# A change to a kernel

A Trainium2 kernel in raw Bass. Each change is traced through the code before it is run; then its result is given, and at the end why.

## The inputs

From the reference program:

~~~python
D_MODEL = 1024
BATCH = 1
SEQ = 128
DEPTH = 2
DEC_BATCH = 1
DEC_SEQ = 256
PAST_LEN = 128
GRID_W = 64
HEAD_DIM = 64
NA_HEADS = 6
NA_WIN_ROWS = 8
NA_WIN_COLS = 16
RET_HEADS = 6
RET_CHUNK = 128
DIFF_HEADS = 4
DIFF_D = 32
DIFF_DV = 64
NA_W = NA_HEADS * HEAD_DIM
RET_W = RET_HEADS * HEAD_DIM
DIFF_W = DIFF_HEADS * DIFF_DV
MIX_W = NA_W + RET_W + DIFF_W
IN_SPLITS = (NA_W, NA_W, NA_W, RET_W, RET_W, RET_W, RET_W, DIFF_W, DIFF_W, DIFF_W)
IN_COLS = sum(IN_SPLITS)
N_GROUPS = 4
EXPERTS_PER_GROUP = 8
N_EXPERTS = N_GROUPS * EXPERTS_PER_GROUP
TOP_K_IN_GROUP = 2
EXPERT_FF = 256
Q_BLOCK = 128
ROPE_BASE = 10000.0
LN_EPS = 1e-5
NEG_INF = -1e30
ALPHA = (2.0 * DEPTH) ** 0.25
BETA = (8.0 * DEPTH) ** -0.25
kernel_name = 'hybrid_na_retention_diffattn_hmoe_flow_step'
~~~

The reference program's inputs, by name, type and shape:

~~~text
x_prompt: float32 [1, 128, 1024]
x_sample: float32 [1, 256, 1024]
c: float32 [1, 1024]
cache_na_k: float32 [1, 2, 128, 6, 64]
cache_na_v: float32 [1, 2, 128, 6, 64]
state_ret: float32 [1, 2, 2, 6, 64, 64]
cache_diff_k: float32 [1, 2, 128, 4, 64]
cache_diff_v: float32 [1, 2, 128, 4, 64]
c_ctx: float32 [1024]
w_mod: float32 [2, 1024, 6144]
b_mod: float32 [2, 6144]
w_in: float32 [2, 1024, 3456]
na_rel_bias: float32 [2, 6, 15, 31]
ret_decay: float32 [2, 2, 6]
ret_gn_w: float32 [2, 384]
ret_gn_b: float32 [2, 384]
diff_lambda: float32 [2, 4, 32]
diff_norm_w: float32 [2, 256]
w_out: float32 [2, 1024, 1024]
ln1_w: float32 [2, 1024]
ln1_b: float32 [2, 1024]
router_group: float32 [2, 1024, 4]
router_expert: float32 [2, 1024, 32]
exp_w_gate: float32 [2, 32, 1024, 256]
exp_w_up: float32 [2, 32, 1024, 256]
exp_w_down: float32 [2, 32, 256, 1024]
ln2_w: float32 [2, 1024]
ln2_b: float32 [2, 1024]
~~~

## The kernel

This version passes the check below. Parts that the changes do not touch are left out, as marked.

~~~python
import math
from collections import deque
from contextlib import ExitStack
import numpy as np
import concourse.bass as bass
from concourse import mybir
F32 = mybir.dt.float32
I32 = mybir.dt.int32
U32 = mybir.dt.uint32
ALU = mybir.AluOpType
ACT = mybir.ActivationFunctionType
AX = mybir.AxisListType
P = 128
D = 1024
DEPTH = 2
CTX = 128
LAT = 256
TOKENS = CTX + LAT
TILES = TOKENS // P
CH = D // P
# ... lines 21 to 36 left out
ROPE_BASE = 10000.0
LN_EPS = 1e-5
NEG_INF = -1e30
ALPHA = (2.0 * DEPTH) ** 0.25
NA_SCALE = HD ** -0.5
RET_SCALE = HD ** -0.5
DIFF_SCALE = DIFF_D ** -0.5
SLOTS = 64
ROUNDS_MAX = TOKENS // SLOTS
PAIRS = EXPERTS // 2
GPAIRS = PER_GROUP // 2
ITEMS_MAX = 16
assert 2 * TOKENS // (SLOTS + 1) <= ITEMS_MAX
OVER_CODES = (ROUNDS_MAX - 1) * PAIRS
ROWS = 1 + 2 * TOKENS
RING = 12
UNIT = 2048
UCOL = UNIT // CH
MOD_W = UNIT
MOD_BLOCKS = 6 * D // MOD_W
WIN_D = [(2688, 256), (2944, 256), (3200, 256)]
WIN_N = [(0, 256), (256, 256), (512, 256), (768, 256), (1024, 128)]
WIN_R = [(1536, 256), (1792, 256), (2048, 256), (2304, 256), (2560, 128), (1152, 256), (1408, 128)]
WIN = WIN_D + WIN_N + WIN_R
assert sum(w for _, w in WIN) == IN_COLS
# ... lines 62 to 69 left out
NKT = NQT + 3 * TOKENS
RQT = NKT + 3 * 512
RKT = RQT + 3 * TOKENS
DQT = RKT + 3 * TOKENS
DKT = DQT + 2 * TOKENS
# ... lines 75 to 77 left out
EB_D, PT_D = RQT, RQT + 4 * TOKENS
EB_N = (DQT, RQT)
PT_N = (DQT + 2 * TOKENS, RQT + 2 * TOKENS)
SQ_D = DQT + 4 * TOKENS
# ... lines 82 to 98 left out
K_COS = K_IOTA + SLOTS
# ... lines 100 to 115 left out
def shape_constants():
# ... lines 117 to 123 left out
    k[:, K_IOTA:K_IOTA + SLOTS] = np.arange(SLOTS)
# ... lines 125 to 128 left out
        for a, at in enumerate((pos // GRID_W, pos % GRID_W)):
# ... lines 130 to 147 left out
    k[:, K_THR:K_THR + ROUNDS_MAX] = SLOTS * np.arange(ROUNDS_MAX)
# ... lines 149 to 165 left out
def front_order():
# ... lines 167 to 196 left out
    assert len(beside) == N_DIFF
    beside += [("pN", u, t) for u in range(8, 13) for t in range(TILES)]
    each = [1] * N_DIFF + [2] * 6 + [1] * 3
    assert len(beside) == sum(each) and len(each) == N_ATT
# ... lines 201 to 257 left out
def places_of_loads():
    spots, items, count = {}, [], [0] * PLACES
    free = deque((p, None) for p in range(RING))
    for l in range(DEPTH):
# ... lines 262 to 266 left out
            place, before = free.popleft()
            count[place] += unit[0] != "rows"
            spots[l, unit] = (place, count[place], before)
        left = [(spots[l, u][0], (l, u)) for u in gone if spots[l, u][0] < RING]
        assert len(left) == RING
        items.append(left[:PAIR_UNITS])
        free = deque(left[PAIR_UNITS:] + [(p, (l, ("item", m))) for m, (p, _) in enumerate(items[l])])
    return spots, items
SPOT, ITEM_SPOT = places_of_loads()
# ... lines 276 to 281 stand in the diff
    c = WIN[u][0]
    return c - 2 * NA_W if c < 3 * NA_W else c - 3 * NA_W
class Signal:
    def __init__(self, sem, step, start):
        self.sem, self.step, self.start = sem, step, start
    def at(self, i, k):
        return i * self.step + (k + self.start)
class Chain:
    def __init__(self, eng, signal, i):
        self.eng, self.links, self.i, self.n = eng, signal, i, 0
    def link(self, ins, wait=lambda eng, signal, value: eng.wait_ge(signal.sem, value)):
# ... lines 293 to 295 left out
def build(nc, x_prompt, x_sample, c, cache_na_k, cache_na_v, state_ret, cache_diff_k, cache_diff_v, c_ctx,
# ... lines 297 to 301 left out
    h2d = nc.dram_tensor("token_rows", (1 + TOKENS, D), F32).ap()
    modd = nc.dram_tensor("mod_rows", (DEPTH, MOD_BLOCKS - 1, 2, MOD_W), F32).ap()
    toeplitz = nc.dram_tensor("toeplitz", (DEPTH, 2, GRID_W, NA_HEADS * 6 * GRID_W), F32).ap()
    with ExitStack() as ctx:
        def sb(name, shape, dt=F32):
            return ctx.enter_context(nc.sbuf_tensor(name, shape, dt))
        def signal(name, step=0, start=0):
            s = Signal(ctx.enter_context(nc.semaphore(name)), step, start)
            if start:
                started.append(s)
            return s
        started = []
        ring = sb("ring", [P, RING, UNIT])
        arena = sb("arena", [P, ARENA])
# ... lines 316 to 346 left out
        items = sb("items", [1, DEPTH * ITEMS_MAX], I32)
        ps = ctx.enter_context(nc.psum_tensor("ps", [P, 8, 512], F32))
        ident = kc[:, K_ID:K_ID + P]
        ones = kc[:, K_ONE:K_ONE + P]
        def at(base, *dims):
            n = math.prod(dims)
            v = arena[:, base:base + n]
            if len(dims) == 2:
                return v.rearrange("p (a b) -> p a b", a=dims[0])
            if len(dims) == 3:
                return v.rearrange("p (a b c) -> p a b c", a=dims[0], b=dims[1])
            return v
        hT = at(HT, CH, TOKENS)
        nqT, nkT = at(NQT, 3, TOKENS), at(NKT, 3, 512)
        rqT, rkT = at(RQT, 3, TOKENS), at(RKT, 3, TOKENS)
        dqT, dkT = at(DQT, 2, TOKENS), at(DKT, 2, 512)
# ... lines 363 to 370 left out
        eb_d, pT_d = [at(EB_D + 768 * i, 2, TOKENS) for i in range(2)], [at(PT_D + TOKENS * i, 3, P) for i in range(2)]
        eb_n, pT_n = [at(i, 2, TOKENS) for i in EB_N], [at(i, 2, TOKENS) for i in PT_N]
        sq_d, sq_r = at(SQ_D, DIFF_W), at(WORK, RET_W)
        mixT = at(MIXT, CH, TOKENS)
# ... lines 375 to 379 left out
        h2, h2T = at(H2, TILES, D), at(H2T, CH, TOKENS)
        xr = [at(XR + D * i, D) for i in range(2)]
        xgT = [at(XGT + D * i, CH, P) for i in range(2)]
        gsel = at(GSEL, TILES, PER_GROUP, SLOTS)
        osel = at(GSEL, TILES, 2, SLOTS)
# ... lines 385 to 389 left out
        def route(*dims):
            v = at(ROUTE + route.used, *dims)
            route.used += math.prod(dims)
            assert ROUTE + route.used <= YB
# ... lines 394 to 400 left out
        oidxu = route(2).bitcast(U32)
# ... lines 402 to 410 left out
        before = route(TILES, EXPERTS)
# ... lines 412 to 414 left out
        found = route(ITEMS_MAX)
        later = route(ITEMS_MAX)
        steps = route(ITEMS_MAX, ROUNDS_MAX - 2)
        shift = route(ITEMS_MAX)
        n_items = route(1)
        iotar = route(SLOTS)
# ... lines 421 to 475 left out
        n_steps = len(IDX_STEPS)
        gsel_ready = signal("gsel_ready", n_steps - 1)
        idx_ready, idx_link, idx_known = signal("idx_ready", n_steps), signal("idx_link", n_steps), signal("idx_known", n_steps)
        xt_ready = signal("xt_ready", 2 * PAIRS)
        xt_act, xt_dve = signal("xt_act", PAIRS), signal("xt_dve", PAIRS)
        gate_ready, up_ready = signal("gate_ready", PAIRS, start=1), signal("up_ready", PAIRS, start=1)
        silu_done, hid_ready = signal("silu_done", PAIRS), signal("hid_ready", PAIRS, start=1)
        hidT_ready, hidT_copied = signal("hidT_ready", PAIRS), signal("hidT_copied", PAIRS, start=1)
# ... lines 484 to 489 stand in the diff
        o_gate, o_up = signal("o_gate", 1, start=1), signal("o_up", 1, start=1)
        o_silu, o_hid = signal("o_silu", 1), signal("o_hid", 1)
        o_hidT, o_hidT_copied = signal("o_hidT", 1), signal("o_hidT_copied", 1)
        o_down = signal("o_down", 1, start=1)
        o_act, o_dve = signal("o_act", 1, start=1), signal("o_dve", 1, start=1)
        o_out, o_stored = signal("o_out", 16), signal("o_stored", 1, start=1)
        var2, rstd2, ln2_done = signal("var2", TILES), signal("rstd2", TILES), signal("ln2_done", TILES)
        combined = signal("combined", TILES)
        dve_link = signal("dve_link", DVE_LINKS)
        pool_link = signal("pool_link", POOL_LINKS)
        passed = signal("passed")
        block = ctx.enter_context(nc.Block())
        def wait_alone(eng, signal, value):
            eng.wait_ge(signal.sem, value)
            eng.sem_inc(passed.sem, 1)
        def items_before(eng, l):
            return eng.value_load(ocount[0:1, bass.ds(l, 1)], min_val=0, max_val=DEPTH * ITEMS_MAX)
        def item_place(l, o0, i):
            rel = nc.s_assert_within(i - o0, 0, ITEMS_MAX - 1,
                                     skip_runtime_bounds_check_because="i runs from o0, at most ITEMS_MAX further")
            return rel
        def item_pair(eng, l, rel):
            return eng.value_load(items[0:1, bass.ds(l * ITEMS_MAX + rel, 1)], min_val=0, max_val=PAIRS - 1)
        def place_of(l, unit):
            return places_of_unit[SPOT[l, unit][0]]
        def full(eng, l, unit):
            place, nth, _ = SPOT[l, unit]
            eng.wait_ge(ring_full[place].sem, 16 * nth)
        def wait_released(eng, l, unit):
            kind, *what = unit
            if kind == "early":
# ... lines 521 to 549 left out
        def _(sp):
            for s in started:
                sp.sem_inc(s.sem, 1)
# ... lines 553 to 578 left out
            def small_loads(l):
# ... lines 580 to 584 left out
                one = bass.ds(l, 1)
# ... lines 586 to 601 left out
                assert n[0] == N_SMALL, n
            def bias_loads(l):
                if l:
                    sp.wait_ge(ln2_done.sem, ln2_done.at(l - 1, TILES))
                one = bass.ds(l, 1)
# ... lines 607 to 630 left out
            def expert_unit(l, e, kind):
                w = (exp_w_gate, exp_w_up, exp_w_down)[kind]
                src = w.rearrange("l e (p c) n -> (l e) p (c n)", p=P)[bass.ds(l * EXPERTS + e, 1)]
                return src.rearrange("o p n -> (o p) n")
            def load_item(l, o0, i):
                p = item_pair(sp, l, item_place(l, o0, i))
# ... lines 637 to 644 left out
            for l in range(DEPTH):
# ... lines 646 to 673 left out
                o1 = items_before(sp, l + 1)
                o0 = items_before(sp, l)
                with sp.If(o1 > o0):
                    with sp.Fori(o0, o1) as i:
                        load_item(l, o0, i)
# ... lines 679 to 686 left out
        def _(pe):
# ... lines 688 to 721 left out
            def front_job(l, j):
# ... lines 723 to 738 left out
                elif kind == "pT":
                    c = (0 if what < 9 else 1152 - 9 * P) + what * P - WIN[where][0]
                    w = unit(l, name)[:, :, c:c + P]
                    for ch in range(CH):
                        mm = pe.matmul(out[:, 0:TOKENS], w[:, ch, :], hT[:, ch, :],
# ... lines 744 to 851 left out
            def values(l, u):
# ... lines 853 to 858 left out
                if kind == "na":
                    if u + 1 < N_ATT:
                        pe.wait_ge(probs_ready.sem, probs_ready.at(l, u + 2))
                    for i in range(keys_of(t) // P):
                        for w in range(2):
# ... lines 864 to 866 left out
                            mm = pe.matmul(ps[half(w), values_bank(u), TOKENS:512], v, pT_n[u % 2][:, w, i * P:(i + 1) * P],
                                           start=(i == 0), stop=(i == keys_of(t) // P - 1))
                else:
# ... lines 870 to 872 left out
                    for i, v in enumerate(vs):
                        mm = pe.matmul(ps[:, 4 + u % 2, TOKENS:TOKENS + HD], pT_d[u % 2][:, i, :], v,
# ... lines 875 to 947 left out
            def places_of(l, k):
                a, b = IDX_STEPS[k]
                pe.wait_ge(gsel_ready.sem, gsel_ready.at(l, k))
                if a >= GPAIRS:
                    pe.wait_ge(xt_dve.sem, xt_dve.at(l, a - 1))
# ... lines 953 to 955 left out
                        mm = pe.matmul(ps[:, IDX_BANK[k], 2 * e:2 * e + 4],
                                       gsel[:, j, e:e + 2, :].rearrange("p e s -> p (e s)"),
                                       tab[:, j, i, :], start=(j == 0), stop=(j == TILES - 1))
                mm.then_inc(idx_ready.sem, 1)
            def turn_half(src, b):
                for k in range(4):
                    mm = pe.transpose(ps[:, 7, k * P:(k + 1) * P], src[:, 4 * b + k::CH], ident)
                return mm
            def rows_T(l, i, b):
# ... lines 965 to 970 stand in the diff
                    pe.wait_ge(xt_act.sem, xt_act.at(l, i + 1))
                turn_half(xr[i % 2], b).then_inc(xt_ready.sem, 1)
            def hidden(l, i, kind):
                if kind == 0:
                    pe.wait_ge(xt_act.sem, xt_act.at(l, i + 1))
                    pe.wait_ge(xt_dve.sem, xt_dve.at(l, i + 1))
                    if i >= 2:
                        pe.wait_ge(hid_ready.sem, hid_ready.at(l, i - 1))
                for w in range(2):
                    full(pe, l, ("pair", i, kind, w))
                for ch in range(CH):
                    for w in range(2):
                        weights = place_of(l, ("pair", i, kind, w))
                        mm = pe.matmul(ps[64 * w:64 * w + 64, 2 * (i % 2) + kind, 0:FF],
                                       xgT[i % 2][:, ch, w * SLOTS:(w + 1) * SLOTS],
# ... lines 986 to 994 left out
            def down(l, i):
                pe.wait_ge(hidT_copied.sem, hidT_copied.at(l, i + 1))
                pe.wait_ge(row_act.sem, row_act.at(l, i))
                pe.wait_ge(row_dve.sem, row_dve.at(l, i))
                for w in range(2):
                    full(pe, l, ("pair", i, 2, w))
                for n in range(2):
                    for j in range(2):
                        for w in range(2):
                            weights = place_of(l, ("pair", i, 2, w))
                            mm = pe.matmul(ps[64 * w:64 * w + 64, 5 + n, :],
                                           hidT[i % 2][:, j, 64 * w:64 * w + 64],
                                           weights[:, j * D + n * 512:j * D + (n + 1) * 512],
                                           start=(j == 0), stop=(j == 1))
                mm.then_inc(down_ready.sem, 1)
            def experts(l):
                places_of(l, 1)
                rows_T(l, 0, 0)
                rows_T(l, 0, 1)
                for i in range(PAIRS):
# ... lines 1015 to 1043 stand in the diff
                        pe.wait_ge(o_full[2 * kind + w].sem, o_full[2 * kind + w].at(i, 16))
                    for ch in range(CH):
                        for w in range(2):
                            mm = pe.matmul(ps[64 * w:64 * w + 64, kind, 0:FF],
                                           xgT[0][:, ch, w * SLOTS:(w + 1) * SLOTS],
                                           ring[:, ITEM_SPOT[l][2 * kind + w][0], ch * FF:(ch + 1) * FF],
                                           start=(ch == 0), stop=(ch == CH - 1))
                    mm.then_inc(done.sem, 1)
                pe.wait_ge(o_hid.sem, o_hid.at(i, 1))
                pe.wait_ge(hidT_copied.sem, hidT_copied.at(l, PAIRS))
                for j in range(2):
                    mm = pe.transpose(ps[:, 4, j * P:(j + 1) * P], hid[0][:, j::2], ident)
                mm.then_inc(o_hidT.sem, 1)
                pe.wait_ge(o_hidT_copied.sem, o_hidT_copied.at(i, 1))
                pe.wait_ge(row_act.sem, row_act.at(l, PAIRS))
                pe.wait_ge(row_dve.sem, row_dve.at(l, PAIRS))
                pe.wait_ge(o_act.sem, o_act.at(i, 0))
                pe.wait_ge(o_dve.sem, o_dve.at(i, 0))
                for w in range(2):
                    pe.wait_ge(o_full[4 + w].sem, o_full[4 + w].at(i, 16))
                for n in range(2):
                    for j in range(2):
                        for w in range(2):
                            mm = pe.matmul(ps[64 * w:64 * w + 64, 5 + n, :], hidT[0][:, j, 64 * w:64 * w + 64],
                                           ring[:, ITEM_SPOT[l][4 + w][0], j * D + n * 512:j * D + (n + 1) * 512],
                                           start=(j == 0), stop=(j == 1))
                mm.then_inc(o_down.sem, 1)
            for l in range(DEPTH):
                pe.wait_ge(row_act.sem, row_act.at(l, 0))
                pe.wait_ge(row_dve.sem, row_dve.at(l, 0))
                for kind, i in FRONT:
                    if l == 0 and kind == "job" and i == JOB_NO["pN", 0, 0]:
                        early_mods(0, 0, CH)
                        early_columns(0)
                    if kind == "job":
                        front_job(l, i)
                    elif kind == "att":
                        if i < N_ATT:
                            scores(l, i)
# ... lines 1083 to 1109 left out
                    early_columns(l + 1)
                rank_products(l, 1, True)
                rank_products(l, 1, False)
                rank_products(l, 2, True)
                first_places(l, (0, 1))
                rank_products(l, 2, False)
                first_places(l, (2,))
                totals(l)
                experts(l)
# ... lines 1119 to 1127 stand in the diff
                pe.wait_ge(o_dve.sem, o_dve.at(o1, 0))
        def drain_to(kind, what, where):
            if kind == "pT":
                dst = nqT[:, what, :] if what < 3 else nkT[:, what - 3, 0:TOKENS] if what < 6 else rqT[:, what - 9, :]
                return TOKENS, dst
            if kind == "pN":
                c0, w = col_of_win(what), WIN[what][1]
                return w, pn[:, where, c0:c0 + w]
            if kind == "nkc":
                return NA_W, nkc
            if kind == "ck":
                return NA_W, nkT[:, :, TOKENS:512]
            if kind == "cdk":
                return DIFF_W, dkT[:, :, TOKENS:512]
            return TOKENS, {"rkT": rkT, "dqT": dqT, "dkT": dkT}[kind][:, what, 0:TOKENS]
# ... lines 1143 to 1148 left out
        def _(act):
# ... lines 1150 to 1173 left out
            def drain_job(l, j):
# ... lines 1175 to 1179 left out
                if kind == "mod":
                    act.activation(modrow_l[what - 1], bank, ACT.Copy).then_inc(job_act.sem, 1)
# ... lines 1182 to 1190 left out
                else:
                    n, dst = drain_to(kind, what, where)
                    act.activation(dst, job_view(j, n, dst), ACT.Copy, scale=RET_SCALE if kind == "rkT" else 1.0)\
                        .then_inc(job_act.sem, 1)
            def early_rows(l):
                act.wait_ge(early_ready.sem, early_ready.at(l, CH))
                act.activation(modrow_e, ps[:, 1, :], ACT.Copy).then_inc(early_done.sem, 1)
            def early_columns(l):
                act.wait_ge(early_ready.sem, early_ready.at(l, CH + 1))
                cols = ps[:, 1, 0:4 * CH].rearrange("p (c s k) -> p s c k", s=2, k=2)
                act.activation(modc[:, 0], cols[:, 0], ACT.Copy)
# ... lines 1202 to 1221 left out
            def copy_probs_T(l, u):
# ... lines 1223 to 1231 left out
                act.activation(dst, src, ACT.Copy).then_inc(probsT_copied.sem, 1)
# ... lines 1233 to 1237 left out
            def copy_rows_T(l, i):
                act.wait_ge(xt_ready.sem, xt_ready.at(l, 2 * i + 1))
                act.activation(xgT[i % 2][:, 0:4, :].rearrange("p a b -> p (a b)"), ps[:, 7, :], ACT.Copy)\
                    .then_inc(xt_act.sem, 1)
            def silu(l, i):
                act.wait_ge(gate_ready.sem, gate_ready.at(l, i + 1))
                act.activation(sil[i % 2], ps[:, 2 * (i % 2), 0:FF], ACT.Silu).then_inc(silu_done.sem, 1)
            def copy_hidden_T(l, i):
                act.wait_ge(hidT_ready.sem, hidT_ready.at(l, i + 1))
                act.activation(hidT[i % 2].rearrange("p a b -> p (a b)"), ps[:, 4, 0:2 * P], ACT.Copy)\
                    .then_inc(hidT_copied.sem, 1)
            def rows_half(l, i):
                act.wait_ge(down_ready.sem, down_ready.at(l, i + 1))
# ... lines 1251 to 1260 stand in the diff
                act.activation(hidT[0].rearrange("p a b -> p (a b)"), ps[:, 4, 0:2 * P], ACT.Copy)\
                    .then_inc(o_hidT_copied.sem, 1)
                act.wait_ge(o_down.sem, o_down.at(i, 1))
                act.wait_ge(rows_out[0].sem, rows_out[0].at(l, rows_out[0].step))
                act.wait_ge(o_stored.sem, o_stored.at(i, 0))
                act.activation(yb[0][:, 0:512], ps[:, 5, :], ACT.Copy).then_inc(o_act.sem, 1)
            for l in range(DEPTH):
                if l == 0:
                    early_rows(0)
                    early_columns(0)
                for kind, i in FRONT:
                    if kind == "job":
                        if i == JOB_NO["pT", 9, 13]:
                            act.wait_ge(head_ready.sem, head_ready.at(l, N_ATT - 1))
                        drain_job(l, i)
                    elif kind == "att":
                        if 1 <= i <= N_ATT:
                            copy_probs_T(l, i - 1)
# ... lines 1279 to 1287 left out
                one = bass.ds(l, 1)
                for t in range(TILES):
                    for b in range(2):
                        act.wait_ge(mixT_ready.sem, mixT_ready.at(l, 2 * t + b + 1))
                        c0, n = MIX_BLOCKS[b][0], len(MIX_BLOCKS[b])
                        act.activation(mixT[:, c0:c0 + n, t * P:(t + 1) * P], bank_4(MIX_BANK[t] + b)[:, 0:n, :], ACT.Copy)\
                            .then_inc(mixT_act.sem, 1)
                act.wait_ge(results_out.sem, results_out.at(l, results_out.step))
                for t in range(TILES):
                    act.wait_ge(h2_ready.sem, h2_ready.at(l, t + 1))
                    if t == 0:
                        act.dma_start(h2d[0:1], h2[0:1, 0, :]).then_inc(h2_stored.sem, 16)
                    act.dma_start(h2d[1 + t * P:1 + (t + 1) * P], h2[:, t, :]).then_inc(h2_stored.sem, 16)
                    for b in range(2):
                        act.wait_ge(h2T_ready.sem, h2T_ready.at(l, 2 * t + b + 1))
                        act.activation(h2T[:, 4 * b:4 * b + 4, t * P:(t + 1) * P], bank_4(6 + b), ACT.Copy)\
                            .then_inc(h2T_act.sem, 1)
                    if t == 1 and l + 1 < DEPTH:
                        early_rows(l + 1)
                if l + 1 < DEPTH:
                    early_columns(l + 1)
                act.wait_ge(gexp_in.sem, gexp_in.at(l, 1))
                act.activation(gtmp, gtmp, ACT.Exp)
                act.activation(gst[:, 4, :], gst[:, 4, :], ACT.Exp).then_inc(gexp_done.sem, 1)
                copy_rows_T(l, 0)
                for i in range(PAIRS):
# ... lines 1314 to 1335 stand in the diff
                for t in range(TILES):
                    act.dma_start(gath[t].rearrange("p k d -> p (k d)"),
                                  rows[1 + 2 * t * P:1 + 2 * (t + 1) * P].rearrange("(p k) d -> p (k d)", k=2))\
                        .then_inc(gathered[t].sem, 16)
        @block.vector
        def _(dve):
            dve.memset(cond[:, :, :], 0.0).then_inc(cond_zero.sem, 1)
            dve.memset(ocount[:, :], 0.0).then_inc(cond_zero.sem, 1)
            dve.memset(items[:, :], 0.0).then_inc(cond_zero.sem, 1)
# ... lines 1345 to 1504 left out
            def head_out(l, u):
                kind, t, h = ATT[u]
                dve.wait_ge(head_ready.sem, head_ready.at(l, u + 1))
                if kind == "na":
                    if t == 0 and h == 0:
                        dve.wait_ge(diff_out.sem, diff_out.at(l, diff_out.step))
                    dve.tensor_copy(pn[:, t, C_NAO + h * HD:C_NAO + (h + 2) * HD], ps[:, values_bank(u), TOKENS:512])\
                        .then_inc(head_done.sem, 1)
                else:
                    dve.tensor_copy(pn[:, t, C_DIFFO + h * HD:C_DIFFO + (h + 1) * HD], ps[:, 4 + u % 2, TOKENS:TOKENS + HD])\
# ... lines 1515 to 1576 left out
            def choose(l, t, chain):
# ... lines 1578 to 1603 left out
                chain.link(dve.tensor_scalar(rankm[:, t, :], mcount[:, t, :], -2.0 * TOKENS, 2.0 * TOKENS, ALU.mult, ALU.add))
            def mark_pair0(l, t, chain):
                dve.wait_ge(ranks_ready.sem, ranks_ready.at(l, t + 1))
                chain.link(dve.tensor_tensor(rankm[:, t, :], rankm[:, t, :], ps[:, RANK_BANK[t], t * EXPERTS:(t + 1) * EXPERTS], ALU.add))
                dve.tensor_tensor(gsel[:, t, 0:2, :], over(rankm[:, t, 0:2], SLOTS),
                                  kc[:, K_IOTA:K_IOTA + SLOTS].unsqueeze(1).to_broadcast([P, 2, SLOTS]), ALU.is_equal)\
# ... lines 1610 to 1617 left out
            def most(l, chain):
                dve.wait_ge(ranks_ready.sem, ranks_ready.at(l, TILES + 1))
                chain.link(dve.tensor_reduce(pmax, ps[:, RANK_BANK[TILES], 0:EXPERTS].rearrange("p (i w) -> p i w", w=2), AX.X, ALU.max))
            def overflow(l, chain):
# ... lines 1622 to 1632 left out
                chain.link(dve.tensor_tensor(ocount[0:1, bass.ds(l + 1, 1)], n_items[0:1, :],
                                             ocount[0:1, bass.ds(l, 1)], ALU.add))
                chain.link(dve.tensor_scalar(later, found, -1.0, float(OVER_CODES), ALU.mult, ALU.add))
                chain.link(dve.tensor_scalar(later, later, float(OVER_CODES - 1), None, ALU.min))
                chain.link(dve.tensor_tensor(steps, over(later, ROUNDS_MAX - 2),
                                             kc[:, K_16:K_16 + ROUNDS_MAX - 2].unsqueeze(1)
                                             .to_broadcast([P, ITEMS_MAX, ROUNDS_MAX - 2]), ALU.is_ge))
                chain.link(dve.tensor_reduce(shift, steps, AX.X, ALU.add))
                chain.link(dve.scalar_tensor_tensor(items[0:1, bass.ds(l * ITEMS_MAX, ITEMS_MAX)], shift[0:1, :],
                                                    -float(PAIRS), later[0:1, :], ALU.mult, ALU.add))
                dve.tensor_scalar(shift, shift, float(SLOTS), float(SLOTS), ALU.mult, ALU.add)\
                    .then_inc(items_known.sem, 1)
                dve.wait_ge(items_known.sem, items_known.at(l, 1))
            def select(l, k):
# ... lines 1647 to 1650 left out
                for j in range(TILES):
                    ins = dve.tensor_tensor(gsel[:, j, e:e + n, :], over(rankm[:, j, 2 * a:2 * b], SLOTS),
                                            kc[:, K_IOTA:K_IOTA + SLOTS].unsqueeze(1).to_broadcast([P, n, SLOTS]),
# ... lines 1654 to 1670 left out
            def copy_rows_T(l, i):
                dve.wait_ge(xt_ready.sem, xt_ready.at(l, 2 * i + 2))
                dve.tensor_copy(xgT[i % 2][:, 4:8, :].rearrange("p a b -> p (a b)"), ps[:, 7, :]).then_inc(xt_dve.sem, 1)
            def hidden(l, i):
                dve.wait_ge(silu_done.sem, silu_done.at(l, i + 1))
                dve.wait_ge(up_ready.sem, up_ready.at(l, i + 1))
                if i >= 2:
                    dve.wait_ge(hidT_ready.sem, hidT_ready.at(l, i - 1))
                dve.tensor_tensor(hid[i % 2], sil[i % 2], ps[:, 2 * (i % 2) + 1, 0:FF], ALU.mult)\
                    .then_inc(hid_ready.sem, 1)
            def rows_half(l, i):
                dve.wait_ge(down_ready.sem, down_ready.at(l, i + 1))
# ... lines 1683 to 1716 stand in the diff
                for kind, i in FRONT:
                    if kind == "job":
                        if i == JOB_NO["pT", 9, 13]:
                            dve.wait_ge(head_ready.sem, head_ready.at(l, N_ATT - 1))
                        drain_job(l, i)
                    elif kind == "rope":
                        rotate(l, i, chain)
                    elif kind == "lambda":
                        lambdas(l, chain)
                    elif kind == "att":
# ... lines 1727 to 1764 left out
                indices(l, 0)
                select(l, 1)
                ln1_rest(l, 2, chain)
                indices(l, 1)
                copy_rows_T(l, 0)
                most(l, chain)
                overflow(l, chain)
                weights(l, chain)
                for i in range(PAIRS):
# ... lines 1774 to 1791 stand in the diff
                    if t == 0:
                        dve.wait_ge(gate2_in.sem, gate2_in.at(l, gate2_in.step))
                    chain.link(dve.tensor_scalar(a, a, wts[:, 0, t:t + 1], None, ALU.mult))
                    chain.link(dve.scalar_tensor_tensor(a, b, wts[:, 1, t:t + 1], a, ALU.mult, ALU.add))
                    dve.tensor_tensor(a, a, gate2[min(t, 1)], ALU.mult).then_inc(combined.sem, 1)
                    dve.wait_ge(combined.sem, combined.at(l, t + 1))
                    chain.link(dve.scalar_tensor_tensor(x[:, t, :], x[:, t, :], ALPHA, a, ALU.mult, ALU.add))
                    moments(t, chain, var2)
                    normalise(l, t, chain)
                assert chain.n == DVE_LINKS, chain.n
        @block.gpsimd
        def _(pool):
            pool.wait_ge(ring_full[SPOT[0, ("win", len(WIN_D) - 1)][0]].sem, 16)
            n_rows, n_cols = 2 * WIN_ROWS - 1, 2 * WIN_COLS - 1
            for l in range(DEPTH):
                for b in range(2):
                    for h in range(NA_HEADS):
                        off = ((l * NA_HEADS + h) * n_rows + 5 - b) * n_cols + WIN_COLS - 1
                        pool.dma_start(toeplitz[l, b].rearrange("p (h r c) -> h r p c", h=NA_HEADS, r=6)[h],
                                      bass.AP(na_rel_bias.tensor, off, [[n_cols, 6], [-1, GRID_W], [1, GRID_W]]))\
# ... lines 1812 to 1834 left out
            def fetch(l, i):
                wait_alone(pool, idx_known, idx_known.at(l, 1 if i == 0 else i // GPAIRS + 2))
                if i >= 2:
                    wait_alone(pool, xt_ready, xt_ready.at(l, 2 * (i - 2) + 2))
                pool.indirect_dma_start(xr[i % 2], None, h2d, bass.IndirectOffsetOnAxis(ap=idxu[:, 2 * i + 1:2 * i + 2], axis=0),
                                        bounds_check=TOKENS, oob_is_err=False).then_inc(xr_in[i % 2].sem, 16)
            def scatter(l, i):
                wait_alone(pool, row_act, row_act.at(l, i + 1))
                wait_alone(pool, row_dve, row_dve.at(l, i + 1))
# ... lines 1844 to 1854 stand in the diff
                                        None, bounds_check=ROWS - 1, oob_is_err=False).then_inc(o_out.sem, 16)
                pool.wait_ge(o_out.sem, o_out.at(i, 16))
                pool.sem_inc(o_stored.sem, 1)
            for l in range(DEPTH):
                chain = Chain(pool, pool_link, l)
                one = bass.ds(l, 1)
                wait_alone(pool, small_in, small_in.at(l, small_in.step))
                chain.link(pool.tensor_scalar(dnw[:, :], dnw[:, :], lamk[:, 1:2], 1.0, ALU.mult, ALU.mult))
                wait_drained(pool, l, JOB_NO["pN", 1, 0], JOB_NO["pN", 2, 0])
                store(new_diff_k[0, one].rearrange("o p h d -> (o p) (h d)"), pn[:, 0, C_DK:C_DK + DIFF_W], diff_out)
                store(new_diff_v[0, one].rearrange("o p h d -> (o p) (h d)"), pn[:, 0, C_DV:C_DV + DIFF_W], diff_out)
                mask_bias(l)
                pool.wait_ge(diff_var.sem, diff_var.at(l, 1))
                chain.link(power(diff_s[:, 2, :], diff_s[:, 1, :], TILES * DIFF_HEADS))
                for t in range(TILES):
# ... lines 1870 to 1897 left out
                for t in range(TILES):
                    pool.wait_ge(var1.sem, var1.at(l, t + 1))
                    power(ln_s[:, t, 15:16], ln_s[:, t, 14:15], 1).then_inc(rstd1.sem, 1)
                wait_alone(pool, logits_ready, logits_ready.at(l, TILES))
                pool.memset(at(XR, 2 * D), 0.0).then_inc(xr_zeroed.sem, 1)
                wait_alone(pool, xr_zeroed, xr_zeroed.at(l, 1))
                wait_alone(pool, h2_stored, h2_stored.at(l, h2_stored.step))
                for i in range(4):
                    fetch(l, i)
# ... lines 1907 to 1919 stand in the diff
                assert chain.n == POOL_LINKS, chain.n
DVE_LINKS = 205
POOL_LINKS = 19
_INS = ['x_prompt', 'x_sample', 'c', 'cache_na_k', 'cache_na_v', 'state_ret', 'cache_diff_k', 'cache_diff_v', 'c_ctx',
        'w_mod', 'b_mod', 'w_in', 'na_rel_bias', 'ret_decay', 'ret_gn_w', 'ret_gn_b', 'diff_lambda', 'diff_norm_w',
        'w_out', 'ln1_w', 'ln1_b', 'router_group', 'router_expert', 'exp_w_gate', 'exp_w_up', 'exp_w_down',
        'ln2_w', 'ln2_b']
_OUTS = [(1, CTX, D), (1, LAT, D), (1, DEPTH, CTX, NA_HEADS, HD), (1, DEPTH, CTX, NA_HEADS, HD),
         (1, DEPTH, 2, RET_HEADS, HD, HD), (1, DEPTH, CTX, DIFF_HEADS, 2 * DIFF_D), (1, DEPTH, CTX, DIFF_HEADS, HD)]
def kernel(**inputs):
    import concourse.bacc as bacc
    from concourse.bass_utils import run_bass_kernel_spmd as run
# ... lines 1932 to 1944 left out
~~~

## The check

Each version is built for the chip and then run in the instruction-level simulator with its race detector on. The run must end, and the outputs must be finite and agree with the reference within bounds. A version can fail by a data race, a semaphore race, a deadlock, NaN or inf, wrong values, a read of memory that it has not written, or a refusal by the build. The simulator fills memory that was never written with NaN and refuses most reads of bytes that still belong to an earlier tile.

## Change 1, to the kernel above

~~~diff
--- before.py
+++ after.py
@@ -276,6 +276,7 @@
 IDX_STEPS = [(0, 1), (1, GPAIRS)] + [(GPAIRS * g, GPAIRS * (g + 1)) for g in range(1, GROUPS)]
 RANK_BANK = (2, 5, 3, 4)
 IDX_BANK = (6, 7, 7, 7, 7)
+ITEM_STEP = PAIRS - 5
 def keys_of(tile):
     return P if tile == 0 else LAT + P
 def col_of_win(u):
@@ -484,6 +485,9 @@
         down_ready = signal("down_ready", PAIRS, start=1)
         row_act, row_dve = signal("row_act", PAIRS, start=1), signal("row_dve", PAIRS, start=1)
         o_full = [signal(f"o_full{s}", 16) for s in range(PAIR_UNITS)]
+        f_sel, f_idx, f_link, f_known = signal("f_sel", 1), signal("f_idx", 1), signal("f_link", 2), signal("f_known", 1)
+        f_xr_in, f_xt = signal("f_xr_in", 16), signal("f_xt", 2)
+        f_xt_act, f_xt_dve = signal("f_xt_act", 1), signal("f_xt_dve", 1)
         o_sel, o_idx, o_link, o_known = signal("o_sel", 1), signal("o_idx", 1), signal("o_link", 1), signal("o_known", 1)
         o_xr_in, o_xt = signal("o_xr_in", 16), signal("o_xt", 2)
         o_xt_act, o_xt_dve = signal("o_xt_act", 1), signal("o_xt_dve", 1)
@@ -965,6 +969,8 @@
                 if b == 0:
                     pe.wait_ge(xr_in[i % 2].sem, xr_in[i % 2].at(l, 16 * (i // 2 + 1)))
                     pe.wait_ge(idx_known.sem, idx_known.at(l, min((i + 1) // GPAIRS + 2, n_steps)))
+                    if i == ITEM_STEP + 2:
+                        pe.wait_ge(f_known.sem, f_known.at(l, 1))
                     if i:
                         pe.wait_ge(xt_dve.sem, xt_dve.at(l, i))
                 else:
@@ -1015,29 +1021,46 @@
                     hidden(l, i, 0)
                     if i + 1 < PAIRS:
                         rows_T(l, i + 1, 0)
+                    else:
+                        first_item_T(l, 0)
                     hidden(l, i, 1)
                     if i + 1 < PAIRS:
                         rows_T(l, i + 1, 1)
+                    else:
+                        first_item_T(l, 1)
                     if i:
                         down(l, i - 1)
                     if i % GPAIRS == 1 and i // GPAIRS + 1 < GROUPS:
                         places_of(l, i // GPAIRS + 2)
+                    if i == ITEM_STEP:
+                        pe.wait_ge(f_sel.sem, f_sel.at(l, 1))
+                        pe.wait_ge(xt_dve.sem, xt_dve.at(l, i + 2))
+                        item_index(item_pair(pe, l, 0)).then_inc(f_idx.sem, 1)
                     hidden_T(l, i)
-                down(l, PAIRS - 1)
-            def item(l, o0, i):
-                p = item_pair(pe, l, item_place(l, o0, i))
-                pe.wait_ge(o_sel.sem, o_sel.at(i, 1))
+            def first_item_T(l, b):
+                if b == 0:
+                    pe.wait_ge(xt_dve.sem, xt_dve.at(l, PAIRS))
+                    pe.wait_ge(f_xr_in.sem, f_xr_in.at(l, 16))
+                else:
+                    pe.wait_ge(f_xt_act.sem, f_xt_act.at(l, 1))
+                turn_half(xr[0], b).then_inc(f_xt.sem, 1)
+            def item_index(p):
                 for j in range(TILES):
                     mm = pe.matmul(ps[:, 7, 0:4], osel[:, j, :, :].rearrange("p e s -> p (e s)"),
                                    tab[:, j, bass.ds(p, 1), :].rearrange("p o k -> p (o k)"),
                                    start=(j == 0), stop=(j == TILES - 1))
-                mm.then_inc(o_idx.sem, 1)
+                return mm
+            def next_item(l, o0, i):
+                p = item_pair(pe, l, item_place(l, o0, i))
+                pe.wait_ge(o_sel.sem, o_sel.at(i, 1))
+                item_index(p).then_inc(o_idx.sem, 1)
                 pe.wait_ge(o_known.sem, o_known.at(i, 1))
                 pe.wait_ge(o_xr_in.sem, o_xr_in.at(i, 16))
                 turn_half(xr[0], 0).then_inc(o_xt.sem, 1)
                 pe.wait_ge(o_xt_act.sem, o_xt_act.at(i, 1))
                 turn_half(xr[0], 1).then_inc(o_xt.sem, 1)
                 pe.wait_ge(o_xt_dve.sem, o_xt_dve.at(i, 1))
+            def item(l, i):
                 pe.wait_ge(hid_ready.sem, hid_ready.at(l, PAIRS))
                 for kind, done in ((0, o_gate), (1, o_up)):
                     for w in range(2):
@@ -1119,9 +1142,17 @@
                 wait_alone(pe, items_known, items_known.at(l, 1))
                 o1 = items_before(pe, l + 1)
                 o0 = items_before(pe, l)
+                down(l, PAIRS - 1)
+                pe.wait_ge(f_xt_act.sem, f_xt_act.at(l, 1))
+                pe.wait_ge(f_xt_dve.sem, f_xt_dve.at(l, 1))
                 with pe.If(o1 > o0):
-                    with pe.Fori(o0, o1) as i:
-                        item(l, o0, i)
+                    pe.sem_inc(o_idx.sem, 1)
+                    pe.sem_inc(o_xt.sem, 2)
+                    item(l, o0)
+                    with pe.If(o1 > o0 + 1):
+                        with pe.Fori(o0 + 1, o1) as i:
+                            next_item(l, o0, i)
+                            item(l, i)
                 pe.wait_ge(row_act.sem, row_act.at(l, PAIRS))
                 pe.wait_ge(row_dve.sem, row_dve.at(l, PAIRS))
                 pe.wait_ge(o_act.sem, o_act.at(o1, 0))
@@ -1251,10 +1282,11 @@
                 if i >= 2:
                     act.wait_ge(rows_out[i % 2].sem, rows_out[i % 2].at(l, 16 * (i // 2)))
                 act.activation(yb[i % 2][:, 0:512], ps[:, 5, :], ACT.Copy).then_inc(row_act.sem, 1)
-            def item(l, i):
+            def next_item(l, i):
                 act.wait_ge(o_xt.sem, o_xt.at(i, 1))
                 act.activation(xgT[0][:, 0:4, :].rearrange("p a b -> p (a b)"), ps[:, 7, :], ACT.Copy)\
                     .then_inc(o_xt_act.sem, 1)
+            def item(l, i):
                 act.wait_ge(o_gate.sem, o_gate.at(i, 1))
                 act.activation(sil[0], ps[:, 0, 0:FF], ACT.Silu).then_inc(o_silu.sem, 1)
                 act.wait_ge(o_hidT.sem, o_hidT.at(i, 1))
@@ -1314,22 +1346,32 @@
                     silu(l, i)
                     if i + 1 < PAIRS:
                         copy_rows_T(l, i + 1)
+                    else:
+                        act.wait_ge(f_xt.sem, f_xt.at(l, 1))
+                        act.activation(xgT[0][:, 0:4, :].rearrange("p a b -> p (a b)"), ps[:, 7, :], ACT.Copy)\
+                            .then_inc(f_xt_act.sem, 1)
                     if i:
                         rows_half(l, i - 1)
                     copy_hidden_T(l, i)
-                    if i == 1:
+                    if i == PAIRS - 1:
                         act.wait_ge(h2_stored.sem, h2_stored.at(l, h2_stored.step))
                         act.dma_start(lnw, ln2_w[one].to_broadcast([P, D])).then_inc(ln2_in.sem, 16)
                         act.dma_start(lnb, ln2_b[one].to_broadcast([P, D])).then_inc(ln2_in.sem, 16)
-                rows_half(l, PAIRS - 1)
                 wait_alone(act, items_known, items_known.at(l, 1))
                 o1 = items_before(act, l + 1)
                 o0 = items_before(act, l)
+                rows_half(l, PAIRS - 1)
                 with act.If(o1 > o0):
-                    with act.Fori(o0, o1) as i:
-                        item(l, i)
+                    act.sem_inc(o_xt_act.sem, 1)
+                    item(l, o0)
+                    with act.If(o1 > o0 + 1):
+                        with act.Fori(o0 + 1, o1) as i:
+                            next_item(l, i)
+                            item(l, i)
                 act.wait_ge(down_ready.sem, down_ready.at(l, PAIRS))
                 act.wait_ge(o_down.sem, o_down.at(o1, 0))
+                act.wait_ge(f_xt_act.sem, f_xt_act.at(l, 1))
+                act.wait_ge(f_xt_dve.sem, f_xt_dve.at(l, 1))
                 for k in range(2):
                     act.wait_ge(rows_out[k].sem, rows_out[k].at(l, rows_out[k].step))
                 act.wait_ge(o_stored.sem, o_stored.at(o1, 0))
@@ -1683,34 +1725,39 @@
                 if i >= 2:
                     dve.wait_ge(rows_out[i % 2].sem, rows_out[i % 2].at(l, 16 * (i // 2)))
                 dve.tensor_copy(yb[i % 2][:, 512:D], ps[:, 6, :]).then_inc(row_dve.sem, 1)
-            def item(l, o0, i):
-                rel = item_place(l, o0, i)
+            def item_marks(l, rel, link, at_link, sel):
                 p = item_pair(dve, l, rel)
                 dve.tensor_scalar(iotar, kc[:, K_IOTA:K_IOTA + SLOTS], shift[:, bass.ds(rel, 1)], None, ALU.add)\
-                    .then_inc(o_link.sem, 1)
-                dve.wait_ge(o_link.sem, o_link.at(i * 2, 1))
+                    .then_inc(link.sem, 1)
+                dve.wait_ge(link.sem, at_link)
                 for j in range(TILES):
                     ins = dve.tensor_tensor(osel[:, j, :, :], over(rankm[:, j, bass.ds(2 * p, 2)], SLOTS),
                                             iotar.unsqueeze(1).to_broadcast([P, 2, SLOTS]), ALU.is_equal)
-                ins.then_inc(o_sel.sem, 1)
-                dve.wait_ge(o_stored.sem, o_stored.at(i, 0))
-                dve.wait_ge(o_idx.sem, o_idx.at(i, 1))
+                ins.then_inc(sel.sem, 1)
+            def item_indices(link, at_link, known):
                 for w in range(2):
                     hp, src = halves(7, 0, 1, w)
                     ins = dve.tensor_scalar(oidxf[hp, :], src, 0.5, kc[hp, K_EMPTY:K_EMPTY + 1], ALU.is_lt, ALU.mult)
-                ins.then_inc(o_link.sem, 1)
-                dve.wait_ge(o_link.sem, o_link.at(i * 2, 2))
+                ins.then_inc(link.sem, 1)
+                dve.wait_ge(link.sem, at_link)
                 for w in range(2):
                     hp, src = halves(7, 0, 1, w)
                     ins = dve.tensor_tensor(oidxu[hp, :], oidxf[hp, :], src, ALU.add)
-                ins.then_inc(o_known.sem, 1)
+                ins.then_inc(known.sem, 1)
+            def next_item(l, o0, i):
+                item_marks(l, item_place(l, o0, i), o_link, o_link.at(i * 2, 1), o_sel)
+                dve.wait_ge(o_stored.sem, o_stored.at(i, 0))
+                dve.wait_ge(o_idx.sem, o_idx.at(i, 1))
+                item_indices(o_link, o_link.at(i * 2, 2), o_known)
                 dve.wait_ge(o_xt.sem, o_xt.at(i, 2))
                 dve.tensor_copy(xgT[0][:, 4:8, :].rearrange("p a b -> p (a b)"), ps[:, 7, :]).then_inc(o_xt_dve.sem, 1)
+            def item(l, i):
                 dve.wait_ge(o_silu.sem, o_silu.at(i, 1))
                 dve.wait_ge(o_up.sem, o_up.at(i, 1))
                 dve.tensor_tensor(hid[0], sil[0], ps[:, 1, 0:FF], ALU.mult).then_inc(o_hid.sem, 1)
                 dve.wait_ge(o_down.sem, o_down.at(i, 1))
                 dve.wait_ge(rows_out[0].sem, rows_out[0].at(l, rows_out[0].step))
+                dve.wait_ge(o_stored.sem, o_stored.at(i, 0))
                 dve.tensor_copy(yb[0][:, 512:D], ps[:, 6, :]).then_inc(o_dve.sem, 1)
             for l in range(DEPTH):
                 chain = Chain(dve, dve_link, l)
@@ -1774,18 +1821,33 @@
                     hidden(l, i)
                     if i + 1 < PAIRS:
                         copy_rows_T(l, i + 1)
+                    else:
+                        dve.wait_ge(f_xt.sem, f_xt.at(l, 2))
+                        dve.tensor_copy(xgT[0][:, 4:8, :].rearrange("p a b -> p (a b)"), ps[:, 7, :]).then_inc(f_xt_dve.sem, 1)
                     if i:
                         rows_half(l, i - 1)
                     if i % GPAIRS == 0 and i // GPAIRS + 1 < GROUPS:
                         select(l, i // GPAIRS + 2)
                     if i % GPAIRS == 1 and i // GPAIRS + 1 < GROUPS:
                         indices(l, i // GPAIRS + 2)
-                rows_half(l, PAIRS - 1)
+                    if i == ITEM_STEP - 1:
+                        item_marks(l, 0, f_link, f_link.at(l, 1), f_sel)
+                    if i == ITEM_STEP:
+                        dve.wait_ge(f_idx.sem, f_idx.at(l, 1))
+                        item_indices(f_link, f_link.at(l, 2), f_known)
                 o1 = items_before(dve, l + 1)
                 o0 = items_before(dve, l)
+                rows_half(l, PAIRS - 1)
                 with dve.If(o1 > o0):
-                    with dve.Fori(o0, o1) as i:
-                        item(l, o0, i)
+                    dve.sem_inc(o_sel.sem, 1)
+                    dve.sem_inc(o_link.sem, 2)
+                    dve.sem_inc(o_known.sem, 1)
+                    dve.sem_inc(o_xt_dve.sem, 1)
+                    item(l, o0)
+                    with dve.If(o1 > o0 + 1):
+                        with dve.Fori(o0 + 1, o1) as i:
+                            next_item(l, o0, i)
+                            item(l, i)
                 for t in range(TILES):
                     dve.wait_ge(gathered[t].sem, gathered[t].at(l, 16))
                     a, b = gath[t][:, 0, :], gath[t][:, 1, :]
@@ -1844,11 +1906,11 @@
                 pool.indirect_dma_start(rows, bass.IndirectOffsetOnAxis(ap=idxu[:, 2 * i:2 * i + 1], axis=0), yb[i % 2],
                                         None, bounds_check=ROWS - 1, oob_is_err=False)\
                     .then_inc(rows_out[i % 2].sem, 16)
-            def item(l, i):
+            def next_item(l, i):
                 wait_alone(pool, o_known, o_known.at(i, 1))
-                wait_alone(pool, xt_ready, xt_ready.at(l, 2 * PAIRS))
                 pool.indirect_dma_start(xr[0], None, h2d, bass.IndirectOffsetOnAxis(ap=oidxu[:, 1:2], axis=0),
                                         bounds_check=TOKENS, oob_is_err=False).then_inc(o_xr_in.sem, 16)
+            def item(l, i):
                 wait_alone(pool, o_act, o_act.at(i, 1))
                 wait_alone(pool, o_dve, o_dve.at(i, 1))
                 pool.indirect_dma_start(rows, bass.IndirectOffsetOnAxis(ap=oidxu[:, 0:1], axis=0), yb[0],
@@ -1907,13 +1969,22 @@
                 for i in range(PAIRS):
                     if i + 4 < PAIRS:
                         fetch(l, i + 4)
+                    if i == ITEM_STEP + 2:
+                        wait_alone(pool, f_known, f_known.at(l, 1))
+                        wait_alone(pool, xt_ready, xt_ready.at(l, 2 * PAIRS - 2))
+                        pool.indirect_dma_start(xr[0], None, h2d, bass.IndirectOffsetOnAxis(ap=oidxu[:, 1:2], axis=0),
+                                                bounds_check=TOKENS, oob_is_err=False).then_inc(f_xr_in.sem, 16)
                     scatter(l, i)
                 wait_alone(pool, items_known, items_known.at(l, 1))
                 o1 = items_before(pool, l + 1)
                 o0 = items_before(pool, l)
                 with pool.If(o1 > o0):
-                    with pool.Fori(o0, o1) as i:
-                        item(l, i)
+                    pool.sem_inc(o_xr_in.sem, 16)
+                    item(l, o0)
+                    with pool.If(o1 > o0 + 1):
+                        with pool.Fori(o0 + 1, o1) as i:
+                            next_item(l, i)
+                            item(l, i)
                 for t in range(TILES):
                     pool.wait_ge(var2.sem, var2.at(l, t + 1))
                     power(ln_s[:, t, 15:16], ln_s[:, t, 14:15], 1).then_inc(rstd2.sem, 1)
~~~

### Trace

1. The diff, hunk by hunk.
 - `ITEM_STEP = PAIRS - 5` = 11 (32 experts, PAIRS 16, GPAIRS 4).
 - Eight `f_*` semaphores. `f_link` and `f_xt` step 2, `f_xr_in` steps 16, the rest step 1.
 - PE `rows_T`: a wait on `f_known` at pair 13.
 - PE `experts`: `item_index` at i=11 into `ps[:, 7, 0:4]`; `first_item_T` at i=15 from `xr[0]` into bank 7; `down(l, 15)` moves out; `item` is split into `next_item` and `item`.
 - PE tail: catch-up `sem_inc` on `o_idx` and `o_xt`, `item(l, o0)`, nested `If`/`Fori` from `o0 + 1`.
 - ACT: copy to `xgT[0]` at i=15; the `lnw`/`lnb` loads move from i=1 to i=15; `rows_half(15)` moves; new tail waits.
 - DVE: `item_marks` at i=10 (`iotar`, `osel`), `item_indices` at i=11 (`oidxf`, `oidxu`), copy to `xgT[0]` at i=15, catch-up increments.
 - Pool: at i=13 a gather into `xr[0]`; `next_item` loses its `xt_ready` wait; catch-up of `o_xr_in` by 16.

2. `osel` and `gsel` share base GSEL. Can `item_marks` at DVE i=10 overwrite marks that PE still needs? IDX_STEPS is (0,1),(1,4),(4,8),(8,12),(12,16). The last `select(l, 4)` is at DVE i=8, its `places_of(l, 4)` at PE i=9, its `indices(l, 4)` at DVE i=9. The wait inside `indices` is left out, but it reads the result of those matmuls, and `places_of` ends in `mm.then_inc(idx_ready.sem, 1)`. On DVE i=10 follows, so the last `gsel` read is over.

3. Are `shift`, `items` and `rankm` ready at DVE i=10? `overflow` runs before the loop and ends with `dve.wait_ge(items_known.sem, items_known.at(l, 1))`. PE reads `items` at i=11 after `pe.wait_ge(f_sel.sem, f_sel.at(l, 1))`, which DVE raises after that wait. The load is evaluated after both waits, so moving ahead of PE's own `items_known` wait exposes nothing.

4. What if a layer has no overflow item? The early work runs regardless. With `found` 0, `later` = min(80, 79) = 79. The name K_16 suggests steps at 16, 32, 48, 64; then `shift` counts 4 and the item is 79 - 64 = 15, inside `max_val=PAIRS - 1`. `shift` becomes 4*64+64 = 320, so `osel` marks ranks 320 and up, which a pair without overflow lacks. Zero sums take the K_EMPTY index, and the gather has `oob_is_err=False`. Rows not gathered keep pair 14's finite data. Nothing is scattered, since that sits in the `If`.

5. Bank 7 at PE i=11. `rows_T(12, 1)` filled it, and `xt_dve.at(l, 13)` says DVE has copied it. ACT's half was copied before `rows_T(12, 1)`, which waits `xt_act`. Then the index matmul writes columns 0:4. Could `rows_T(13, 0)` overwrite them before DVE reads? It carries `if i == ITEM_STEP + 2: pe.wait_ge(f_known.sem, ...)`, and `f_known` is incremented by the last DVE instruction of `item_indices`, behind the `f_link` wait. Closed, for a same-bank collision also.

6. Cycle at i=10..12? DVE i=10 marks after `rows_half(9)`, which needs `down(9)` at PE i=10. PE i=11 issues `rows_T(12)` and `down(10)` before waiting `f_sel` and `xt_dve`; DVE i=11 needs `hidden(11)`, the rows 12 transpose and `down(10)`, all issued. DVE then waits `f_idx`, which PE raises before `hidden_T(11)`. No cycle.

7. The early gather. Pool i=13 waits `f_known` and `xt_ready.at(l, 30)`: both halves of pair 14, the last even pair, have been transposed. `fetch(14)` was issued at pool i=10, and PE waited for its `xr_in`. The old contents are dead. Pool gets there after `scatter(12)`, needing `down(12)` at PE i=13, which follows `rows_T(14, 1)`; the wait is already met. PE i=15 waits `f_xr_in`, which needs only work of step 13. No hang.

8. `first_item_T`. Half 0 waits `xt_dve.at(l, 16)`, so pair 15's half has left bank 7. Half 1 waits `f_xt_act`; ACT supplies it after `silu(15)`, whose gate matmuls precede half 0. `xgT[0]` was last read by `hidden(14, 1)`; MATMULs complete in program order on TensorE, as the Trainium skill's TensorE page states, so `f_xt` implies that read is over. DVE copies after `f_xt.at(l, 2)` and PE waits both `f_xt_act` and `f_xt_dve` before `item`.

9. Is the late `down(l, 15)` a trap? It waits `hidT_copied` 16, `row_act` and `row_dve` for 15 rows; ACT and DVE run `rows_half(14)` in their i=15 before the tail. Pool's `scatter(15)` follows from `rows_half(15)`, now ahead of the `If`. Closed.

10. Counter catch-up, entering with o0 = n. `o_idx` n → n+1, next matmul n+2 = `at(n+1, 1)`. `o_xt` 2n → 2n+2; ACT waits 2n+3, DVE 2n+4. `o_link` 2n+2; waits 2n+3 and 2n+4. `o_sel`, `o_known`, `o_xt_act`, `o_xt_dve` go to n+1. `o_xr_in` goes to 16n+16, and the wait `at(n+1, 16)` is for 16n+32. Can one increment stand in for another? Each wait needs the sum of every increment so far. A sequencer `sem_inc` may fire before engine work completes, as the PSUM page warns, but the early work is covered by real `f_*` completion signals: PE's item takes no data readiness from the catch-up values.

11. `next_item` for n+1. It overwrites `osel`: the earlier PE read ended before `f_idx`, or `o_idx` later. `oidxu`: `o_stored.at(n+1, 0)` = n+2, so the first scatter has landed. `xr[0]` without the `xt_ready` wait: the gather waits `o_known`, which follows DVE's `o_idx` wait, whose matmul PE issues after the first item's transposes. Bank 7: PE has waited `f_xt_act`/`f_xt_dve`, or `o_xt_act`/`o_xt_dve` for later items. `yb[0]`: DVE's `item` gained its own `o_stored.at(i, 0)`, ACT's already had one.

12. Banks 0, 1 and 4 in `item(l, o0)`: `hid_ready.at(l, PAIRS)` precedes the gate matmuls and `hidT_copied.at(l, PAIRS)` the transposes. Banks 5 and 6 wait `row_act`/`row_dve` at 16. Unchanged guards.

13. End of layer. With no items, `gath`, which may share arena with `xr` or `xgT`, is loaded by ACT after `f_xt_act` and `f_xt_dve`, and these follow the early gather and both transposes. `h2d` is rewritten by ACT in layer 1, also after them. `lnw`/`lnb` loading later keeps `h2_stored` before it and the same two increments.

14. Build. `items` with `rel` = 0 is a static slice as in `items_before`; `o0 + 1` is register arithmetic like `i - o0`; the helpers are defined before `experts(l)` is called. Eight more semaphores against the 256 on the core, of which some are reserved; the total is not printed. The waits in `load_item` are left out and not guessed at.

15. Weighing: no fault is met. The riskiest new access is the early `ps[:, 7, 0:4]` matmul amid the row transposes; `pe.wait_ge(f_known.sem, f_known.at(l, 1))` before pair 13 closes it. The residue is the unseen sp waits and a DMA semaphore that Pool also raises by 16. A pass is forecast.

Verdict before the run: it passes the check (chance of passing: 82 in 100).

### Result

The version passed the check.

## Why change 1 passed

A near version failed with a data race:

~~~text
RaceCondition: Single-core race (core 0)
WRITE(arena) without proper synchronization with prior op WRITE(arena) which is DVE instruction #483, but this WRITE is only synchronized with DVE instructions through #482. The current op is SDMA packets on HWDGE queue of Activation (qActDynamicHW) engines 0,1,2,3,4,5,6,7,8,9,10,11,12,13,14,15 (#7 on engine 0).
Prior Instruction I-8204 : DVE TensorCopy wait:S[o_xt]>=R[DVE_tmp_8198] out=[dt.float32@arena_set+8704:[[17152, 128], [1, 512]]] in=[dt.float32@ps_set+3584:[[4096, 128], [1, 512]]]  update:S[o_xt_dve]++1
[cut]
~~~

From that version to this one (the hunks that bear on the fault; 7 others are left out):

~~~diff
--- before.py
+++ after.py
@@ -1051,5 +1051,15 @@
                                    start=(j == 0), stop=(j == TILES - 1))
                 return mm
-            def item(l, o0, i):
+            def next_item(l, o0, i):
+                p = item_pair(pe, l, item_place(l, o0, i))
+                pe.wait_ge(o_sel.sem, o_sel.at(i, 1))
+                item_index(p).then_inc(o_idx.sem, 1)
+                pe.wait_ge(o_known.sem, o_known.at(i, 1))
+                pe.wait_ge(o_xr_in.sem, o_xr_in.at(i, 16))
+                turn_half(xr[0], 0).then_inc(o_xt.sem, 1)
+                pe.wait_ge(o_xt_act.sem, o_xt_act.at(i, 1))
+                turn_half(xr[0], 1).then_inc(o_xt.sem, 1)
+                pe.wait_ge(o_xt_dve.sem, o_xt_dve.at(i, 1))
+            def item(l, i):
                 pe.wait_ge(hid_ready.sem, hid_ready.at(l, PAIRS))
                 for kind, done in ((0, o_gate), (1, o_up)):
@@ -1082,13 +1092,4 @@
                                            start=(j == 0), stop=(j == 1))
                 mm.then_inc(o_down.sem, 1)
-                p = item_pair(pe, l, item_place(l, o0, i, 1))
-                pe.wait_ge(o_sel.sem, o_sel.at(i, 1))
-                item_index(p).then_inc(o_idx.sem, 1)
-                pe.wait_ge(o_known.sem, o_known.at(i, 1))
-                pe.wait_ge(o_xr_in.sem, o_xr_in.at(i, 16))
-                turn_half(xr[0], 0).then_inc(o_xt.sem, 1)
-                pe.wait_ge(o_xt_act.sem, o_xt_act.at(i, 1))
-                turn_half(xr[0], 1).then_inc(o_xt.sem, 1)
-                pe.wait_ge(o_xt_dve.sem, o_xt_dve.at(i, 1))
             for l in range(DEPTH):
                 pe.wait_ge(row_act.sem, row_act.at(l, 0))
@@ -1146,6 +1147,11 @@
                 pe.wait_ge(f_xt_dve.sem, f_xt_dve.at(l, 1))
                 with pe.If(o1 > o0):
-                    with pe.Fori(o0, o1) as i:
-                        item(l, o0, i)
+                    pe.sem_inc(o_idx.sem, 1)
+                    pe.sem_inc(o_xt.sem, 2)
+                    item(l, o0)
+                    with pe.If(o1 > o0 + 1):
+                        with pe.Fori(o0 + 1, o1) as i:
+                            next_item(l, o0, i)
+                            item(l, i)
                 pe.wait_ge(row_act.sem, row_act.at(l, PAIRS))
                 pe.wait_ge(row_dve.sem, row_dve.at(l, PAIRS))
@@ -1356,10 +1363,14 @@
                 rows_half(l, PAIRS - 1)
                 with act.If(o1 > o0):
-                    with act.Fori(o0, o1) as i:
-                        item(l, i)
+                    act.sem_inc(o_xt_act.sem, 1)
+                    item(l, o0)
+                    with act.If(o1 > o0 + 1):
+                        with act.Fori(o0 + 1, o1) as i:
+                            next_item(l, i)
+                            item(l, i)
                 act.wait_ge(down_ready.sem, down_ready.at(l, PAIRS))
                 act.wait_ge(o_down.sem, o_down.at(o1, 0))
-                act.wait_ge(f_xt.sem, f_xt.at(l, 2))
-                act.wait_ge(o_xt.sem, o_xt.at(o1, 0))
+                act.wait_ge(f_xt_act.sem, f_xt_act.at(l, 1))
+                act.wait_ge(f_xt_dve.sem, f_xt_dve.at(l, 1))
                 for k in range(2):
                     act.wait_ge(rows_out[k].sem, rows_out[k].at(l, rows_out[k].step))
@@ -1734,5 +1745,12 @@
                     ins = dve.tensor_tensor(oidxu[hp, :], oidxf[hp, :], src, ALU.add)
                 ins.then_inc(known.sem, 1)
-            def item(l, o0, i):
+            def next_item(l, o0, i):
+                item_marks(l, item_place(l, o0, i), o_link, o_link.at(i * 2, 1), o_sel)
+                dve.wait_ge(o_stored.sem, o_stored.at(i, 0))
+                dve.wait_ge(o_idx.sem, o_idx.at(i, 1))
+                item_indices(o_link, o_link.at(i * 2, 2), o_known)
+                dve.wait_ge(o_xt.sem, o_xt.at(i, 2))
+                dve.tensor_copy(xgT[0][:, 4:8, :].rearrange("p a b -> p (a b)"), ps[:, 7, :]).then_inc(o_xt_dve.sem, 1)
+            def item(l, i):
                 dve.wait_ge(o_silu.sem, o_silu.at(i, 1))
                 dve.wait_ge(o_up.sem, o_up.at(i, 1))
@@ -1742,10 +1760,4 @@
                 dve.wait_ge(o_stored.sem, o_stored.at(i, 0))
                 dve.tensor_copy(yb[0][:, 512:D], ps[:, 6, :]).then_inc(o_dve.sem, 1)
-                item_marks(l, item_place(l, o0, i, 1), o_link, o_link.at(i * 2, 1), o_sel)
-                dve.wait_ge(o_stored.sem, o_stored.at(i, 1))
-                dve.wait_ge(o_idx.sem, o_idx.at(i, 1))
-                item_indices(o_link, o_link.at(i * 2, 2), o_known)
-                dve.wait_ge(o_xt.sem, o_xt.at(i, 2))
-                dve.tensor_copy(xgT[0][:, 4:8, :].rearrange("p a b -> p (a b)"), ps[:, 7, :]).then_inc(o_xt_dve.sem, 1)
             for l in range(DEPTH):
                 chain = Chain(dve, dve_link, l)
@@ -1828,6 +1840,13 @@
                 rows_half(l, PAIRS - 1)
                 with dve.If(o1 > o0):
-                    with dve.Fori(o0, o1) as i:
-                        item(l, o0, i)
+                    dve.sem_inc(o_sel.sem, 1)
+                    dve.sem_inc(o_link.sem, 2)
+                    dve.sem_inc(o_known.sem, 1)
+                    dve.sem_inc(o_xt_dve.sem, 1)
+                    item(l, o0)
+                    with dve.If(o1 > o0 + 1):
+                        with dve.Fori(o0 + 1, o1) as i:
+                            next_item(l, o0, i)
+                            item(l, i)
                 for t in range(TILES):
                     dve.wait_ge(gathered[t].sem, gathered[t].at(l, 16))
~~~

The easiest place to break is the end of a layer, where ACT issues the `gath[t]` loads. The trace says that `gath` may share arena with `xr` or `xgT`. A `gath` load must follow the last copy into `xgT[0]`, and a count showing that PE filled bank 7 does not show that.

The near version put the next item's copy at the end of `item`, after `o_down`. For the copies into `xgT[0]`, ACT's tail waited only `f_xt.at(l, 2)` and `o_xt.at(o1, 0)`, which PE's transposes raise. The message names the DVE TensorCopy that waits on `o_xt` and updates `o_xt_dve`, against a write by SDMA packets of ACT's queue; that DMA is likely a `gath` load. Ordering reached #482, one short of the copy, #483.

Here `next_item` copies before `item` computes. PE runs `pe.wait_ge(o_xt_dve.sem, o_xt_dve.at(i, 1))` before the matmuls that end in `o_down`, so ACT's `o_down.at(o1, 0)` covers every loop copy. The early copy is covered directly by `act.wait_ge(f_xt_dve.sem, f_xt_dve.at(l, 1))`, items or none.

The deciding rule, from the message and the code: the wait must be on the copy's own completion, on a later compute instruction of the copying engine, or on something later that depends on it.

On a chip. No chip run of this version is shown, and a pass in the simulator leaves that open.

The trace in hindsight. The forecast was right. Step 13 came closest: it puts the `gath` loads after `f_xt_act` and `f_xt_dve`. It treats only "With no items". The case with items, which the near version's message shows, has loop copies only from the second item on; these close through PE's `o_xt_dve` wait and `o_down`, and no step says so. Step 15 ranked the bank 7 index matmul as riskiest; the shown race lay in the arena.

The recounted values hold: `ITEM_STEP` 11, `later` 79, `shift` 320, `xt_ready` 30, `o_xt` 2n+3 and 2n+4, `o_stored` n+2.

Steps 2 and 4 rested on left-out lines or the name `K_16`, and step 13 on an unprinted arena overlap. The pass settles, for the simulator and the executed paths, the doubts about the sp waits.

To carry over. When a copy is moved early or to a loop's end, check that whoever reuses its destination waits on the copy's completion, on a later compute instruction of the copying engine, or on work that depends on it, with zero items and with several, and not on the signal that released the copy.
